# A change to a kernel

A Trainium2 kernel in raw Bass for eight cores. Each change is traced through the code before it is run; then its result is given, and at the end why.

## The inputs

From the reference program:

~~~python
D_MODEL = 1024
BATCH = 8
SEQ = 2048
DEPTH = 1
DEC_BATCH = 128
DEC_SEQ = 8
PAST_LEN = 16384
PAGE_SIZE = 128
D_A = D_MODEL
D_B = D_MODEL
K_A = 3
K_B = 31
PLE_DIM = 256
EPS = 1e-6
LN_EPS = 1e-5
SPLITS = [D_A, 2 * D_A, 3 * D_A, 4 * D_A,
          4 * D_A + D_B, 4 * D_A + 2 * D_B, 4 * D_A + 3 * D_B,
          4 * D_A + 3 * D_B + D_MODEL]
D_IN = 4 * D_A + 3 * D_B + 2 * D_MODEL
kernel_name = "hybrid_shortconv_conformer_conv_decoder_step"
def setup_inputs(seed: int = 0) -> dict:
    key = jax.random.key(seed)
    ks = jax.random.split(key, 24)
    f32 = jnp.float32
    def nrm(k, shape, scale):
        return jax.random.normal(k, shape, f32) * scale
    return {
        "x_prompt": nrm(ks[0], (BATCH, SEQ, D_MODEL), 1.0),
        "x_sample": nrm(ks[1], (DEC_BATCH, DEC_SEQ, D_MODEL), 1.0),
        "state_conv_a": nrm(ks[2], (DEPTH, DEC_BATCH, K_A - 1, D_A), 1.0),
        "state_conv_b": nrm(ks[3], (DEPTH, DEC_BATCH, K_B - 1, D_B), 0.5),
        "p_prompt": nrm(ks[4], (DEPTH, BATCH, SEQ, PLE_DIM), 1.0),
        "p_sample": nrm(ks[5], (DEPTH, DEC_BATCH, DEC_SEQ, PLE_DIM), 1.0),
        "g_mix": 1.0 + nrm(ks[6], (DEPTH, D_MODEL), 0.02),
        "w_in": nrm(ks[7], (DEPTH, D_MODEL, D_IN), D_MODEL ** -0.5),
        "w_conv_a": nrm(ks[8], (DEPTH, K_A, D_A), K_A ** -0.5),
        "w_out_a": nrm(ks[9], (DEPTH, D_A, D_MODEL), D_A ** -0.5),
        "w_conv_b": nrm(ks[10], (DEPTH, K_B, D_B), K_B ** -0.5),
        "b_conv_b": nrm(ks[11], (DEPTH, D_B), 0.02),
        "ln_g": 1.0 + nrm(ks[12], (DEPTH, D_B), 0.02),
        "ln_b": nrm(ks[13], (DEPTH, D_B), 0.02),
        "w_out_b": nrm(ks[14], (DEPTH, D_B, D_MODEL), D_B ** -0.5),
        "w_o": nrm(ks[15], (DEPTH, D_MODEL, D_MODEL), D_MODEL ** -0.5),
        "w_pe": nrm(ks[16], (DEPTH, PLE_DIM, D_MODEL), PLE_DIM ** -0.5),
        "g_ple": 1.0 + nrm(ks[17], (DEPTH, D_MODEL), 0.02),
        "w_pg": nrm(ks[18], (DEPTH, D_MODEL, D_MODEL), D_MODEL ** -0.5),
        "g_final": 1.0 + nrm(ks[19], (D_MODEL,), 0.02),
    }
~~~

## The kernel

This version passes the check below. Parts that the changes do not touch are left out, as marked.

~~~python
import collections
import contextlib
import numpy as np
import concourse.bass as bass
import concourse.mybir as mybir
from concourse.bass_utils import run_bass_kernel_spmd
F32 = mybir.dt.float32
BF16 = mybir.dt.bfloat16
AF = mybir.ActivationFunctionType
ALU = mybir.AluOpType
D = 1024
NCH = 8
# ... lines 13 to 37 left out
def unit_order():
    units = []
    for b in range(len(BLOCKS)):
        o = [("bg", 0), ("bv", 0), ("bg", 1), ("bv", 1)]
        for j in range(NCH):
            o += [("ah", j), ("ac", j), ("az", j), ("ab", j)]
# ... lines 44 to 56 left out
WCOL = dict(bg=5, bv=4, ah=2, ac=1, az=3, ab=0, ga=7, zb=6, gb=8)
# ... lines 58 to 101 left out
def x_order():
    o = []
    for b, blk in enumerate(BLOCKS):
        o += [("next", n) for n in FIRST[b]]
        o.append(("own", blk["g0"]))
        for t in range(blk["nt"]):
            if t + 1 < blk["nt"] and not (b == 0 and t == 6):
                o.append(("own", blk["g0"] + t + 1))
            if b == 0 and t == 5:
                o += [("next", 7), ("own", 7), ("next", 8)]
# ... lines 112 to 147 left out
COUNTERS = (
    ["bg", "bv", "ah", "ac", "az", "ab", "ga", "oa", "zb", "gb", "ob"]
    + ["turned", "conv", "lnsum", "proj", "turn", "emb", "gate"]
# ... lines 151 to 173 left out
def build_program():
# ... lines 175 to 199 left out
    with contextlib.ExitStack() as st:
# ... lines 201 to 274 left out
        unit_done = dict(bg=s.bg, bv=s.bv, ah=s.ah, ac=s.ac, az=s.az, ab=s.ab, ga=s.ga, oa=s.oa, zb=s.zb, gb=s.gb,
                         ob=s.ob)
        unit_out = dict(bg=s.e_bg, bv=s.e_bv, ah=s.e_ah, ac=s.sext, az=s.e_az, ab=s.e_ab, ga=s.e_ga, oa=s.e_oa,
# ... lines 278 to 317 left out
        def tensor_program(e):
# ... lines 319 to 324 left out
            def slot_free(t):
# ... lines 326 to 329 left out
                elif t - n >= NSLOT[b]:
                    ob, okind, oj = UNITS[t - NSLOT[b]]
                    pe.wait_ge(unit_out[okind], unit_count(ob, okind, oj))
                elif b == 1:
# ... lines 334 to 345 left out
            def from_u(b, kind, j, ready=None):
                t = UPOS[b, kind, j]
                w = weights(t)
                slot_free(t)
                for lo, hi in columns(0):
                    if b == 0:
                        pe.wait_ge(s.ut, 8)
                    else:
                        for n in range(lo // 128, hi // 128):
                            pe.wait_ge(s_und[n % 2], 16 * (n // 2 + 1))
                    for k in range(NCH):
                        if ready and lo == 512 and k == 3:
                            ready()
                        if ready and lo == 512 and k == 5:
                            weights(t + 1)
                        if ready and lo == 512 and k == 6:
                            slot_free(t + 1)
                        if b == 1 and lo == 512 and k == 7:
                            pe.wait_ge(s.und0, 16 * 5)
                            if NU < t <= NU + 6 * NCH:
                                emptied(t - 1)
                            if t == NU + 6 * NCH + 1:
                                pe.wait_ge(s.t1, 16)
                            for n in range(NCH):
                                mm(sf(kind, j), w[:, 128 * n:128 * n + 128], uT[:, n, NP:TM], n == 0, n == 7)
                        i = mm(pf(b, kind, j, lo, hi), w[:, 128 * k:128 * k + 128], uT[:, k, lo:hi], k == 0, k == 7)
                i.then_inc(unit_done[kind], 1)
# ... lines 373 to 382 left out
            def conv_ready(b, j):
# ... lines 384 to 392 left out
                elif j > 0:
# ... lines 394 to 398 left out
            def conv(b, j):
                v = j % 2
                at, step, extra = CONV_AT[b]
                conv_ready(b, j)
                for r in range(16):
                    for q in range(4):
                        g = 16 * q + r
                        i = mm(psf[32 * q:32 * q + 32, at + step * r:at + step * r + extra + NCOL],
                               wcv[v][0:96, 32 * g:32 * g + 32],
                               R[v][0:96, g * W + NSEQ - extra:g * W + NSEQ + NCOL], True, True, (0, 32 * q))
                i.then_inc(s.conv, 1)
# ... lines 410 to 435 left out
                    fill(6)
                turn(5)
                fill(2)
                part(0, 0, 512).then_inc(s.bg, 1)
                turn(6)
                part(1, 0, 512).then_inc(s.bv, 1)
                turn(7)
                part(0, 512, 768)
                part(1, 512, 768)
                part(0, 768, 1024).then_inc(s.bg, 1)
                part(1, 768, 1024).then_inc(s.bv, 1)
                part(2, 0, 512).then_inc(s.bg, 1)
                part(2, 512, 1024).then_inc(s.bg, 1)
                part(3, 0, 512).then_inc(s.bv, 1)
                part(3, 512, 1024).then_inc(s.bv, 1)
            def norm_sums(b):
                TQ = (NP + BLOCKS[b]["ns"]) // 4
                pe.wait_ge(s.csum, 8 * b + 8)
                pe.wait_ge(s.csumsq, 7 * b + 7)
                for q in range(4):
                    for bank, src in ((6, accs), (7, accq)):
                        i = mm(ps[32 * q:32 * q + 32, bank, 0:TQ], onesq[:], src[:, TQ * q:TQ * q + TQ], True, True,
                               (0, 32 * q))
                i.then_inc(s.lnsum, 1)
            def pair_free(b, kind, t):
                before = pair_before(b, kind, t)
                if before is not None:
                    okind, ot = before
                    if okind == "T":
                        pe.wait_ge(s.u2c, 2 * b + 2)
                    else:
                        pe.wait_ge(pair_out[okind], BLOCKS[b]["g0"] + ot + 1)
            def proj(b, t):
                pair_free(b, "A", t)
                p = pair_of(b, "A", t)
                for k in range(NCH):
                    pe.wait_ge(s.m, 8 * b + k + 1)
                    pe.wait_ge(s_wo[k], 16 * (b + 1))
                    for h in range(2):
                        i = mm(ps[:, p + h, :], mT[:, k, 128 * t:128 * t + 128], wo_t[k][:, 512 * h:512 * h + 512],
                               k == 0, k == 7)
                i.then_inc(s.proj, 1)
            def embed(b, t):
                pair_free(b, "pe", t)
                p = pair_of(b, "pe", t)
                pe.wait_ge(s.pt, 16 * (b + 1))
                for q in range(2):
                    pe.wait_ge(s_we[q], 16 * (b + 1))
                    for h in range(2):
                        i = mm(ps[:, p + h, :], pT[:, q, 128 * t:128 * t + 128], wpe_t[q][:, 512 * h:512 * h + 512],
                               q == 0, q == 1)
                i.then_inc(s.emb, 1)
            def gate(b, t):
                pair_free(b, "pg", t)
                p = pair_of(b, "pg", t)
                if t < 2:
                    pe.wait_ge(s.u2c, 2 * b + t + 1)
                else:
                    pe.wait_ge(s_u2d[t % 3], 16 * TURNS[b, t])
                closing = b == 1 and t == 8
                order = [(k, h) for h in range(2) for k in range(NCH)] if closing else \
                    [(k, h) for k in range(NCH) for h in range(2)]
                for k, h in order:
                    pe.wait_ge(s.wscaled, 8 * b + k + 1)
                    i = mm(ps[:, p + h, :], u2T[t % 3][:, k, :], wpg_t[k][:, 512 * h:512 * h + 512], k == 0, k == 7)
                    if closing and k == 7:
                        i.then_inc(s.gate, 1)
                if not closing:
                    i.then_inc(s.gate, 1)
            def turn_tile(b, t):
                pe.wait_ge(s.xbf, XBF[b, t])
                for k in range(NCH):
                    i = e.transpose(out=psb[:, pair_of(b, "T", 0) + t, 128 * k:128 * k + 128],
                                    in_=xb[t][:, 128 * k:128 * k + 128], identity=idb[:])
                i.then_inc(s.turn, 1)
            for b, blk in enumerate(BLOCKS):
                if b == 0:
                    head()
                else:
                    for j in range(2):
# ... lines 516 to 539 stand in the diff
                for kind, j in (u[1:] for u in UNITS[b * NU + 6 * NCH:(b + 1) * NU]):
                    if kind in ("oa", "ob"):
                        from_y(b, kind, j)
                    else:
                        from_u(b, kind, j)
                    if kind == "ga" and j == 0:
                        norm_sums(b)
                pe.wait_ge(s.lnv, 6 * (b + 1))
                proj(b, 0)
                pe.wait_ge(s.e_oa, 8 * b + 8)
                pe.wait_ge(s.e_gb, 8 * b + 8)
                proj(b, 1)
                pe.wait_ge(s.e_ob, 8 * b + 8)
                turn_tile(b, 0)
                for kind, t in PAIRS[b][3:]:
                    if kind == "A":
                        proj(b, t)
                    elif kind == "pe":
                        embed(b, t)
                    else:
                        gate(b, t)
                        if t == 0:
                            turn_tile(b, 1)
        def scalar_program(e):
            ac = Engine(e)
            def square_rows(kind, i, src, col, n=D, dst=junk):
                ac.wait_ge(s.squared, SQPOS[kind, i])
                e.activation(out=dst[:, 0:n], in_=src, func=AF.Square, scale=0.0625 if kind == "a" else 0.03125,
                             accum_out=ssq[:, col:col + 1]).then_inc(s.squared, 1)
            def head_tanh(j, h):
                n = 2 * j + h + 1
                ac.wait_ge(s.bg, n)
                dst = t_gate if j == 0 else t_sq
                bank = HEAD_BANK["bg", j][h]
                e.activation(out=dst[:, 512 * h:512 * h + 512], in_=ps[:, bank, :], func=AF.Tanh,
                             scale=0.5).then_inc(s.e_bg, 1)
            def glu_tanh(b, j):
                c, T = 8 * b + j, NP + BLOCKS[b]["ns"]
                ac.wait_ge(s.bg, c + 3)
                if b == 1 and j == 0:
                    ac.wait_ge(s.eadd, 7)
                ac.wait_ge(s.e_bv, c + 2)
                e.activation(out=t_gate[:, 0:T], in_=pf(b, "bg", j, 0, T), func=AF.Tanh, scale=0.5).then_inc(s.e_bg, 1)
            def conv_halo(b, j):
                c, v = 8 * b + j, j % 2
                if b == 0:
                    ac.wait_ge(s.tt, c + 1)
                    e.copy(out=halo_t[:, j, :, :], in_=tt[v][:, :, W - 2:W]).then_inc(s.vkept, 1)
                else:
                    ac.wait_ge(s.vkept, j + 1)
                    if j >= 2:
                        ac.wait_ge(s_rr[v], 192 * (c // 2))
                    else:
                        ac.wait_ge(s.proj, 8)
                    e.copy(out=tt[v][:, :, NSEQ:NSEQ + 2], in_=halo_t[:, j, :, :]).then_inc(s.vhalo, 1)
            def sample_history(j):
                v = j % 2
                ac.wait_ge(s_vh[v], 16 * (j // 2 + 1))
                ac.wait_ge(s_rr[v], 192 * ((8 + j) // 2 + 1))
                e.activation(out=R[v][0:96, :].rearrange("p (g w) -> p g w", w=W)[:, :, 0:NSEQ],
                             in_=RS[v][0:96, :].rearrange("p (g n) -> p g n", n=NSEQ), func=AF.Copy,
                             scale=2.0).then_inc(s.vhist, 1)
            def square_conv(b, j):
                c, T = 8 * b + j, NP + BLOCKS[b]["ns"]
                ac.wait_ge(s.t2, c + 1)
                if b == 1:
                    ac.wait_ge(s.csamp, j + 1)
                if j == 0:
                    dst = accq
                    if b == 0:
                        ac.wait_ge(s.ut, 8)
                    else:
                        ac.wait_ge(s.xnn, 9)
                        ac.wait_ge(s.und0, 16 * 5)
                        ac.wait_ge(s.und1, 16 * 4)
                else:
                    dst = t_sq
                    ac.wait_ge(s.csumsq, 7 * b + j - 1)
                    ac.wait_ge(s.e_bv, 4)
                    if b == 1:
# ... lines 620 to 661 left out
            def merge_gate(b, kind, j):
# ... lines 663 to 665 left out
                    dst = tmp[0]
                    if j == 0:
                        ac.wait_ge(s.e_bv, 8 * b + 10)
                    else:
                        ac.wait_ge(s.e_oa, 8 * b + j)
                else:
                    dst = tmp[closing_tmp(kind, j)]
                    p = CLOSING.index((kind, j))
                    if p == 0:
                        ac.wait_ge(s.e_oa, 8 * b + 3)
                    elif p < 4:
                        ac.wait_ge(s.yb, 8 * b + [0, 7, 8, 6][p])
                    else:
                        okind, oj = CLOSING[p - 4]
                        ac.wait_ge(s.e_oa if okind == "ga" else s.m, 8 * b + oj + 1)
                e.activation(out=dst[:, 0:T], in_=pf(b, kind, j, 0, T), func=AF.Tanh, scale=0.5).then_inc(
                    unit_out[kind], 1)
            def norm_gate(b, j):
                c, T = 8 * b + j, NP + BLOCKS[b]["ns"]
                ac.wait_ge(s.zb, c + 1)
                if j == 0:
                    ac.wait_ge(s.sext, 8 * b + 8)
                elif j < 3:
                    ac.wait_ge(s.ya, 8 * b + 8)
                else:
                    ac.wait_ge(s.yb, 8 * b + j - 2)
                e.activation(out=tmp[1 + j % 3][:, 0:T], in_=pf(b, "zb", j, 0, T), func=AF.Silu).then_inc(s.e_zb, 1)
            def norm_silu(b, j):
                T, tx = NP + BLOCKS[b]["ns"], tmp[5 - j % 2]
                ac.wait_ge(s.nadd, 8 * b + j + 1)
                e.activation(out=tx[:, 0:T], in_=tx[:, 0:T], func=AF.Silu, scale=vcol(V_LNG, j),
                             bias=vcol(V_LNB, j)).then_inc(s.ynorm, 1)
            def scale_gate_rows(b, k):
                ac.wait_ge(s_wp[k], 16 * (b + 1))
                e.activation(out=wpg_t[k], in_=wpg_t[k], func=AF.Copy, scale=vcol(V_GPLE, k)).then_inc(s.wscaled, 1)
            def rows_bf16(b, t):
                g = BLOCKS[b]["g0"] + t
                ac.wait_ge(s.hres, g + 1)
                if t in (2, 3):
                    ac.wait_ge(s.turn, 2 * b + t - 1)
                elif t > 3:
                    ac.wait_ge(s_u2d[(t - 2) % 3], 16 * TURNS[b, t - 2])
                e.copy(out=xb[t % 2], in_=Abuf[t % 3]).then_inc(s.xbf, 1)
            def gate_tanh(b, t, h=None):
                g, p = BLOCKS[b]["g0"] + t, pair_of(b, "pg", t)
                lo, hi = (0, D) if h is None else (512 * h, 512 * h + 512)
                ac.wait_ge(s.gate, g + 1 + (h or 0))
                ac.wait_ge(s.ars, g + 1)
                if t >= 3:
                    ac.wait_ge(s.yout, g - 2)
                else:
                    ac.wait_ge(s.m, 8 * b + 8)
                e.activation(out=Bbuf[t % 3][:, lo:hi], in_=psf[:, 512 * p + lo:512 * p + hi], func=AF.Tanh,
                             scale=rsd[:, COL_A + g:COL_A + g + 1]).then_inc(s.gtanh, 1)
            def next_squares(n, ahead=False):
                k, there = x_slot("next", n)
                ac.wait_ge(s_xs[k], there)
                square_rows("n", n, xs[k], COL_N + n, dst=xb[1] if ahead else junk)
            def row_root(g):
                ac.wait_ge(s.squared, SQPOS["b", g] + 1)
                if g == 16:
                    ac.wait_ge(s.zero, 2)
                e.activation(out=rsd[:, COL_B + g:COL_B + g + 1], in_=ssq[:, COL_B + g:COL_B + g + 1], func=AF.Sqrt,
                             bias=epsc[:, 0:1]).then_inc(s.broot, 1)
            e.dma_start(out=identf, in_=ident_d).then_inc(s.identf, 16)
            ac.wait_ge(s.zero, 1)
            e.activation(out=ssq[:, 63:64], in_=epsc[:, 0:1], func=AF.Square)
            for t in range(8):
                ac.wait_ge(s_xh[t], 16)
                square_rows("h", t, cbuf[:, t, 0:D], COL_HEAD + t)
            head_tanh(0, 0)
            head_tanh(0, 1)
            head_tanh(1, 0)
            head_tanh(1, 1)
            for b, blk in enumerate(BLOCKS):
                nt, g0 = blk["nt"], blk["g0"]
                if b == 1:
                    glu_tanh(b, 0)
                    conv_halo(b, 0)
                    glu_tanh(b, 1)
# ... lines 746 to 753 stand in the diff
                        conv_halo(b, j)
                    if b == 0 and j == 1:
                        square_conv(b, 0)
# ... lines 757 to 762 stand in the diff
                    if b == 1 and j > 0:
                        square_conv(b, j)
                    if j + 2 < NCH:
                        glu_tanh(b, j + 2)
                        if b == 1:
# ... lines 768 to 774 stand in the diff
                merge_gate(b, "ga", 0)
                norm_gate(b, 0)
                norm_gate(b, 1)
                merge_gate(b, "ga", 1)
                norm_silu(b, 0)
                norm_gate(b, 2)
                norm_silu(b, 1)
                merge_gate(b, "ga", 2)
                norm_silu(b, 2)
                for j in range(3, NCH):
                    norm_gate(b, j)
                    norm_silu(b, j)
                for j in range(NCH):
                    if j >= 3:
                        merge_gate(b, "ga", j)
                    merge_gate(b, "gb", j)
                    if j >= 4:
                        scale_gate_rows(b, 2 * j - 8)
                        scale_gate_rows(b, 2 * j - 7)
                for n in FIRST[b]:
                    next_squares(n, True)
                def row_squares(t):
                    ac.wait_ge(s.eadd, g0 + t + 1)
                    square_rows("b", g0 + t, Bbuf[t % 3], COL_B + g0 + t)
                def own_squares(t):
                    square_rows("a", g0 + t, Abuf[t % 3], COL_A + g0 + t)
                rows_bf16(b, 0)
                if b == 0:
                    own_squares(0)
                    rows_bf16(b, 1)
                    next_squares(2)
                    for t in range(1, 5):
                        gate_tanh(b, t - 1)
                        own_squares(t)
                        next_squares(t + 2)
                        rows_bf16(b, t + 1)
                        row_squares(t - 1)
                    gate_tanh(b, 4)
                    own_squares(5)
                    next_squares(7)
                    rows_bf16(b, 6)
                    row_squares(4)
                    next_squares(8)
                    rows_bf16(b, 7)
                    gate_tanh(b, 5)
                    own_squares(6)
                    own_squares(7)
                    gate_tanh(b, 6)
                    row_squares(5)
                    gate_tanh(b, 7)
                    row_squares(6)
                    row_squares(7)
                    continue
                for t in range(nt):
                    if t > 0:
                        gate_tanh(b, t - 1)
                    if t + 1 == nt:
                        ac.wait_ge(s.hres, g0 + nt)
                    own_squares(t)
                    if t + 2 < nt:
                        rows_bf16(b, t + 1)
                    if t + 1 == nt:
                        gate_tanh(b, t, 0)
                        gate_tanh(b, t, 1)
                    if t > 0:
                        row_squares(t - 1)
                t = nt - 1
                if b == 1:
                    row_root(g0 + t - 1)
                    for h in range(2):
                        ac.wait_ge(s.eadd, g0 + nt + h)
                        square_rows("b", g0 + t + h, Bbuf[t % 3][:, 512 * h:512 * h + 512], COL_B + g0 + t + h, 512)
                    row_root(g0 + t)
                    ac.wait_ge(s.yout, g0 + nt + 1)
                    e.dma_start(out=y_d[NTOK - 128:NTOK, 512:1024], in_=ybuf[t % 3][:, 512:1024]).then_inc(s.yh1, 16)
        def vector_program(e):
            dv = Engine(e)
            def head_value(j, h):
                n = 2 * j + h + 1
                dv.wait_ge(s.bv, n)
# ... lines 855 to 912 left out
            def short_gate(b, j):
                c, T = 8 * b + j, NP + BLOCKS[b]["ns"]
                dv.wait_ge(s.ab, c + 1)
                dv.wait_ge(s.e_az, c + 1)
                i = e.tensor_tensor(out=t_z[:, 0:NP], in0=pf(b, "ab", j, 0, NP), in1=t_z[:, 0:NP], op=ALU.mult)
                if b == 1:
                    i = e.tensor_tensor(out=t_z[:, NP:T], in0=sf("ab", j), in1=t_z[:, NP:T], op=ALU.mult)
                i.then_inc(s.e_ab, 1)
            def taps(b, j, ks):
# ... lines 922 to 925 left out
                for k in ks:
# ... lines 927 to 930 left out
                    elif c > 0:
# ... lines 932 to 947 left out
            def conv_out(b, j):
                c = 8 * b + j
                dv.wait_ge(s.conv, c + 1)
                if c > 0:
                    dv.wait_ge(s.t2, c)
                zv = t_Z[:, 0:NP].rearrange("p (h b r c) -> p b r h c", h=NPH, b=2, r=16)
                at, step, extra = CONV_AT[b]
                cp = psf[:, at:at + 16 * step].rearrange("p (r n) -> p r n", n=step)
                for n in range(2):
                    o = extra + 32 * n
                    i = e.transpose(out=zv[:, n], in_=cp[:, :, o:o + 32].rearrange("p r (h c) -> p r h c", c=2))
                if b == 1:
                    if j > 0:
                        dv.wait_ge(s.csamp, j)
                    else:
                        dv.wait_ge(s.gate, 8)
                        dv.wait_ge(s.squared, SQPOS["b", 7] + 1)
                    i = e.transpose(out=Zs[:, 0:512].rearrange("p (h r c) -> p r h c", h=16, r=16),
                                    in_=cp[:, :, 0:32].rearrange("p r (h c) -> p r h c", c=2))
                i.then_inc(s.t1, 1)
            def conv_turn(b, j):
                c = 8 * b + j
                dv.wait_ge(s.t1, c + 1)
                if b == 1:
                    dv.wait_ge(s.proj, 8)
                    for i in range(3):
                        dv.wait_ge(s_yd[i], 16 * stores_before(1, i))
                e.transpose(out=cbuf[:, j, 0:NP], in_=t_Z[:, 0:NP]).then_inc(s.t2, 1)
# ... lines 976 to 1064 left out
            def last_rows_bf16():
                g, p = 16, pair_of(1, "A", 8)
                k, there = x_slot("own", g)
# ... lines 1068 to 1076 left out
            def residual(b, t):
                g, p = BLOCKS[b]["g0"] + t, pair_of(b, "A", t)
                k, there = x_slot("own", g)
# ... lines 1080 to 1092 left out
                dv.wait_ge(s.gtanh, g + 1 + (h or 0))
                e.scalar_tensor_tensor(out=B[:, lo:hi], in0=B[:, lo:hi], scalar=1.0,
                                       in1=psf[:, 512 * p + lo:512 * p + hi], op0=ALU.add,
                                       op1=ALU.mult).then_inc(s.emul, 1)
            def embedded(b, t, h=None):
                g = BLOCKS[b]["g0"] + t
                A, B = Abuf[t % 3], Bbuf[t % 3]
                lo, hi = (0, D) if h is None else (512 * h, 512 * h + 512)
                dv.wait_ge(s.emul, g + 1 + (h or 0))
                e.scalar_tensor_tensor(out=B[:, lo:hi], in0=B[:, lo:hi], scalar=0.5, in1=A[:, lo:hi], op0=ALU.mult,
                                       op1=ALU.add).then_inc(s.eadd, 1)
            def row_reciprocal(g):
                dv.wait_ge(s.broot, g - 14)
                e.reciprocal(out=rsd[:, COL_B + g:COL_B + g + 1], in_=rsd[:, COL_B + g:COL_B + g + 1]).then_inc(s.brs, 1)
            def out_rows(b, t, h=None):
                g = BLOCKS[b]["g0"] + t
                lo, hi = (0, D) if h is None else (512 * h, 512 * h + 512)
                dv.wait_ge(s.brs, g + 1)
                dv.wait_ge(s.gfin, 16 * (b + 1))
                before = stores_before(b, t)
                if before > 0:
                    dv.wait_ge(s_yd[t % 3], 16 * before)
                if t < 3:
                    dv.wait_ge(s.ob, 8 * b + 8)
                e.scalar_tensor_tensor(out=ybuf[t % 3][:, lo:hi], in0=Bbuf[t % 3][:, lo:hi],
                                       scalar=rsd[:, COL_B + g:COL_B + g + 1], in1=gfin[:, lo:hi], op0=ALU.mult,
                                       op1=ALU.mult).then_inc(s.yout, 1)
            def next_rows(n):
                k, there = x_slot("next", n)
                dv.wait_ge(s.nrs, n + 1)
                dv.wait_ge(s.gmix, 16)
                dv.wait_ge(s_xs[k], there)
                if n >= 2:
                    dv.wait_ge(s_und[n % 2], 16 * (n // 2))
                else:
                    dv.wait_ge(s.nadd, 8)
                e.scalar_tensor_tensor(out=xn[n % 2], in0=xs[k], scalar=rsd[:, COL_N + n:COL_N + n + 1], in1=gmixb,
                                       op0=ALU.mult, op1=ALU.mult).then_inc(s.xnn, 1)
            e.memset(mhalf[:], -0.5)
            e.memset(epsc[:], EPS)
            e.memset(Zv[:, 0:512], 0.0).then_inc(s.zero, 1)
            e.memset(onesq[:], 1.0 / D)
            e.memset(halo_s[:], 0.0)
            for v in range(2):
                e.memset(tt[v][:, :, 0:NSEQ + 2], 0.0)
            dv.wait_ge(s.identf, 16)
            e.tensor_copy(out=idb[:], in_=identf).then_inc(s.ident, 1)
            dv.wait_ge(s.vecs, 16)
            e.tensor_scalar(out=vecs[:, V_B2:V_B2 + 8], in0=vecs[:, V_B2:V_B2 + 8], scalar1=2.0, scalar2=None,
                            op0=ALU.mult).then_inc(s.init, 1)
            def head_scale(t):
                dv.wait_ge(s_xh[t], 16)
                dv.wait_ge(s.hrs, t + 1)
                if t >= 4:
                    dv.wait_ge(s.turned, t - 3)
                e.tensor_scalar(out=xh[t % 4], in0=cbuf[:, t, 0:D], scalar1=rsd[:, COL_HEAD + t:COL_HEAD + t + 1],
                                scalar2=None, op0=ALU.mult).then_inc(s.xn, 1)
            def head_turned(t):
                dv.wait_ge(s.turned, t + 1)
                e.tensor_tensor(
                    out=uT[:, :, 128 * t:128 * t + 128],
                    in0=psb[:, 6 + t % 2, :].rearrange("p (k t) -> p k t", t=128),
                    in1=vecs[:, V_GMIX:V_GMIX + 8].unsqueeze(2).to_broadcast([128, NCH, 128]),
                    op=ALU.mult).then_inc(s.ut, 1)
            head_scale(0)
            head_scale(1)
            for t in range(8):
                head_turned(t)
                if t + 2 < 8:
                    head_scale(t + 2)
            head_value(0, 0)
            head_value(0, 1)
            by_phases(0, 0)
            head_value(1, 0)
            head_value(1, 1)
            by_phases(0, 1)
            for b, blk in enumerate(BLOCKS):
                nt, g0 = blk["nt"], blk["g0"]
                if b == 1:
                    for j in range(2):
# ... lines 1173 to 1186 stand in the diff
                        sample_conv_out(7)
                    taps(b, j, [0, 1])
                    if b == 1 and j == 7:
# ... lines 1190 to 1196 stand in the diff
                        sample_conv_out(j)
                    taps(b, j, [2])
                    short_gate(b, j)
                    short_out(b, j)
# ... lines 1201 to 1206 stand in the diff
                        norm_sums(b, j)
                    if j + 2 < NCH:
                        glu_value(b, j + 2)
                        by_phases(b, j + 2)
                norm_factors(b)
                merged(b, "oa", 0)
                norm(b, 0)
                norm(b, 1)
                if b == 1:
                    merged(b, "oa", 1)
                norm_out(b, 0)
                if b == 0:
                    merged(b, "oa", 1)
                norm(b, 2)
                norm_out(b, 1)
                merged(b, "oa", 2)
                for j in range(2, NCH):
                    if j + 1 < NCH:
                        norm(b, j + 1)
                    norm_out(b, j)
                for j in range(NCH):
                    if j >= 3:
                        merged(b, "oa", j)
                    merged(b, "ob", j)
                for n in FIRST[b][:1]:
                    next_rows(n)
                residual(b, 0)
                for n in FIRST[b][1:]:
                    next_rows(n)
                tile_turned(b, 0)
                residual(b, 1)
                tile_turned(b, 1)
                if b == 0:
                    next_rows(2)
                    for t in range(1, 5):
                        gated(b, t - 1)
                        residual(b, t + 1)
                        embedded(b, t - 1)
                        next_rows(t + 2)
                        out_rows(b, t - 1)
                    gated(b, 4)
                    residual(b, 6)
                    embedded(b, 4)
                    next_rows(7)
                    residual(b, 7)
                    out_rows(b, 4)
                    next_rows(8)
                    gated(b, 5)
                    embedded(b, 5)
                    gated(b, 6)
                    embedded(b, 6)
                    out_rows(b, 5)
                    gated(b, 7)
                    embedded(b, 7)
                    out_rows(b, 6)
                    out_rows(b, 7)
                    continue
                for t in range(1, nt - 1):
                    gated(b, t - 1)
                    if t + 2 < nt:
                        residual(b, t + 1)
                    else:
                        last_rows_bf16()
                    embedded(b, t - 1)
                    if t + 2 == nt:
                        residual(b, t + 1)
                    out_rows(b, t - 1)
                gated(b, nt - 2)
                embedded(b, nt - 2)
                t = nt - 1
                if b == 1:
                    for h in range(2):
                        gated(b, t, h)
                        embedded(b, t, h)
                    row_reciprocal(g0 + t - 1)
                    out_rows(b, t - 1)
                    c0 = COL_B + g0 + t
                    dv.wait_ge(s.squared, SQPOS["b", g0 + nt] + 1)
                    e.tensor_tensor(out=ssq[:, c0:c0 + 1], in0=ssq[:, c0:c0 + 1], in1=ssq[:, c0 + 1:c0 + 2],
                                    op=ALU.add).then_inc(s.zero, 1)
# ... lines 1287 to 1289 left out
        def gpsimd_program(e):
# ... lines 1291 to 1308 left out
            def conv_weight(b, j):
                c, v = 8 * b + j, j % 2
                if j >= 2:
                    po.wait_ge(s.conv, c - 1)
                elif b == 1:
                    po.wait_ge(s.proj, 8)
                e.dma_start(out=wcv[v][0:96, :], in_=w_cv[j, :, :]).then_inc(s_cw[v], 16)
            def sample_history(j):
                v = j % 2
                if j >= 2:
                    po.wait_ge(s.vhist, j - 1)
                else:
                    po.wait_ge(s.proj, 8)
                e.dma_start(out=RS[v][0:96, :], in_=sb_d[j, :, :]).then_inc(s_vh[v], 16)
# ... lines 1323 to 1348 left out
            def resident(b, n):
                po.wait_ge(s.conv, 8 * b + 8)
# ... lines 1351 to 1354 left out
                elif n < 16:
# ... lines 1356 to 1372 left out
            for b, blk in enumerate(BLOCKS):
                nt, g0, n0 = blk["nt"], blk["g0"], b * NU
                nres = 0
                for t in range(n0, n0 + NU):
# ... lines 1377 to 1390 left out
                    if kind == "ah" and 0 < j < 7:
                        conv_weight(b, j + 1)
                        if b == 1:
                            sample_history(j + 1)
# ... lines 1395 to 1402 left out
                if b == 0:
# ... lines 1404 to 1413 left out
                    sample_history(0)
                    inv_root("b", 6, COL_B + 6, s.brs)
                    conv_weight(1, 1)
                    sample_history(1)
# ... lines 1418 to 1423 left out
        def sync_program(e):
# ... lines 1425 to 1428 left out
            def x_load(i):
                what, n = XORDER[i]
                k = i % NXS
                if i >= NXS:
                    owhat, on = XORDER[i - NXS]
                    if owhat == "own":
# ... lines 1435 to 1445 left out
            def shifted(b, j):
# ... lines 1447 to 1452 left out
                if j >= 2:
                    sp.wait_ge(s.conv, c - 1)
                elif b == 1:
# ... lines 1456 to 1640 left out
~~~

## The check

Each version is built for the chip and then run in the instruction-level simulator with its race detector on. The run must end, and the outputs must be finite and agree with the reference within bounds. A version can fail by a data race, a semaphore race, a deadlock, NaN or inf, wrong values, a read of memory that it has not written, or a refusal by the build. The simulator fills memory that was never written with NaN and refuses most reads of bytes that still belong to an earlier tile.

## Change 1, to the kernel above

~~~diff
--- before.py
+++ after.py
@@ -516,24 +516,28 @@
                         from_u(b, "bg", j)
                         from_u(b, "bv", j)
                 for j in range(NCH):
-                    after_ah = j if b == 1 and j > 0 or 1 < j < 7 else 0 if b == 0 and j == 1 else None
+                    after_ah = j if (b == 1 and j > 0 or j > 1) and j < 7 else 0 if b == 0 and j == 1 else None
                     own = lambda: conv_ready(b, j)
                     if after_ah is None:
                         from_u(b, "ah", j)
                     else:
                         from_u(b, "ah", j, lambda: conv_ready(b, after_ah))
                         conv(b, after_ah)
-                    if (b, j) == (0, 7):
+                    if j == 7:
                         from_u(b, "ac", j, own)
                         conv(b, 7)
                     else:
                         from_u(b, "ac", j)
-                    if (b, j) in ((1, 0), (0, 1)):
+                    if (b, j) == (0, 1):
                         from_u(b, "az", j, own)
                         conv(b, j)
                     else:
                         from_u(b, "az", j)
-                    from_u(b, "ab", j)
+                    if (b, j) == (1, 0):
+                        from_u(b, "ab", j, own)
+                        conv(b, j)
+                    else:
+                        from_u(b, "ab", j)
                     if j + 2 < NCH:
                         from_u(b, "bg", j + 2)
                         from_u(b, "bv", j + 2)
@@ -746,8 +750,8 @@
                     conv_halo(b, 1)
                 for j in range(NCH):
                     short_in(b, j)
-                    if b == 1 and j == 0:
-                        sample_history(0)
+                    if b == 1 and j == 7:
+                        sample_history(7)
                     if b == 0 and j < 2:
                         conv_halo(b, j)
                     elif b == 0 and j + 1 < NCH:
@@ -757,6 +761,8 @@
                     if b == 0 and 1 < j < 7:
                         square_conv(b, j)
                     short_shift(b, j)
+                    if b == 1 and j == 0:
+                        sample_history(0)
                     short_gate(b, j)
                     if b == 0 and j in (1, 7):
                         square_conv(b, j)
@@ -768,7 +774,7 @@
                             if j == 0:
                                 square_conv(b, 0)
                             conv_halo(b, j + 2)
-                    if b == 1 and j + 1 < NCH:
+                    if b == 1 and j < 6:
                         sample_history(j + 1)
                     if b == 0 and j == 6:
                         conv_halo(b, 7)
@@ -1173,14 +1179,14 @@
                         glu_value(b, j)
                         by_phases(b, j)
                 for j in range(NCH):
-                    if b == 1 and j > 0 or 1 < j < 7:
+                    if (b == 1 and j > 0 or j > 1) and j < 7:
                         conv_out(b, j)
                         conv_turn(b, j)
                     elif j == 1:
                         conv_out(b, 0)
                         conv_turn(b, 0)
                     short_in(b, j)
-                    if b == 0 and j == 7:
+                    if j == 7:
                         conv_out(b, j)
                         conv_turn(b, j)
                     if b == 1 and j == 7:
@@ -1190,7 +1196,7 @@
                         norm_sums(b, 7)
                     if b == 0 and j > 0:
                         norm_sums(b, j - (j == 1))
-                    if (b, j) in ((1, 0), (0, 1)):
+                    if (b, j) == (0, 1):
                         conv_out(b, j)
                         conv_turn(b, j)
                     elif b == 1 and j < 7:
@@ -1201,6 +1207,8 @@
                     if b == 0 and j == 1:
                         norm_sums(b, 1)
                     if b == 1 and j == 0:
+                        conv_out(1, 0)
+                        conv_turn(1, 0)
                         sample_conv_out(0)
                         norm_sums(b, 0)
                     if b == 1 and 0 < j < 7:
~~~

### Trace

1. The hunks, in order.
   - Tensor program: `after_ah` loses block 1, j = 7. The `j == 7` branch now runs conv(1,7) after "ac". The (1,0) case moves from "az" to "ab". Touched: s.conv, the CONV_AT banks, unit slots, sf.
   - Scalar, first hunk: `sample_history(7)` sits after `short_in(1,7)`, and the j = 0 call leaves that place. Touched: R, RS, s.vhist.
   - Scalar, second hunk: `sample_history(0)` now follows `short_shift(1,0)`.
   - Scalar, third hunk: the bound `j + 1 < NCH` becomes `j < 6`.
   - Vector, first hunk: conv_out and conv_turn at the top of the loop stop at j = 6. The j = 7 pair moves after `short_in` for both blocks. Touched: t_Z, Zs, cbuf, s.t1, s.t2.
   - Vector, second hunk: `if (b, j) in ((1, 0), (0, 1))` becomes `if (b, j) == (0, 1)`, with an `elif b == 1 and j < 7` kept below it.
   - Vector, third hunk: `conv_out(1, 0)` and `conv_turn(1, 0)` are added before the existing `sample_conv_out(0)`.

2. Tensor order in block 1. At j = 0, `(b == 1 and j > 0 or j > 1) and j < 7` is false and the fallback gives None, so "ah", "ac" and "az" are plain, and "ab" carries `own`, followed by conv(1,0). At j = 3 the value is 3, so conv(1,3) follows "ah". At j = 7 it is None, so conv(1,7) follows "ac". Each of the eight convs is issued once and in order, so s.conv ends at 16. In block 0, j = 1 gives 0, j = 2..6 give j, and j = 7 gives None, all as before.

3. The lambda `own` captures b and j by name. It is called inside `from_u` in the same trip, so it sees the current values. This closes on the spot.

4. Scalar counts in block 1. `sample_history(0)` runs at j = 0 after short_shift. At the ends of trips j = 0..5 the calls are 1..6. At j = 7 the call is 7, after `short_in`. That is eight calls in ascending order, so s.vhist ends at 8. The GpSimd side waits `po.wait_ge(s.vhist, j - 1)` before refilling RS; for j = 7 that is 6, which the earlier calls give. The count closes.

5. Could `sample_history(7)` come too late for the tensor engine? conv_ready(1,7) is now reached inside "ac" 7. The scalar engine must get past `short_in(1,7)` to raise vhist. If that function waited for s.ac at 16, a cycle would exist. The body of `short_in`, like that of conv_ready, is left out, so this stays undecided.

6. Could the moved "ab" unit of j = 0 wait on something behind conv(1,0)? Inside its second column range it waits `slot_free(t + 1)`, and t + 1 is the "bg" unit of j = 2. That wait needs an older unit's drain. NSLOT is left out, but the drains of units up to "az" 0 come from earlier work on the scalar and vector queues. Whether the vector queue really reaches that work depends on its own order, traced next.

7. Vector, block 1, j = 0, before the change. The lines from 1193 are `if (b, j) in ((1, 0), (0, 1)):`, then conv_out, conv_turn, then `elif b == 1 and j < 7:` whose body is the next printed line, `sample_conv_out(j)`. For (1,0) the first arm is taken, so the elif arm is skipped. The only sample call of that trip is the later one under `if b == 1 and j == 0:`.

8. Vector, same trip, after the change. `(1, 0) == (0, 1)` is false. The elif test `b == 1 and j < 7` is true for j = 0. So `sample_conv_out(0)` runs there, before `taps(b, j, [2])`, `short_gate` and `short_out`. Only later come conv_out(1,0), conv_turn(1,0) and a second `sample_conv_out(0)`. The function is therefore called twice for j = 0, the first time ahead of the transposes that produce its input. For j = 1..6 the elif call still follows the conv_out at the top of the trip, as before.

9. What does the premature call need? conv_out with b = 1 writes Zs with `i = e.transpose(out=Zs[:, 0:512]...` and ends with `i.then_inc(s.t1, 1)`. Its protection of Zs for j > 0 is `dv.wait_ge(s.csamp, j)`, so s.csamp is the count that says the sample part of Zs was consumed. The consumer is thus sample_conv_out. The Trainium skill's VectorE page says that DRAIN does not make a same-engine read after write safe, so a reader of Zs needs a wait on the completion of that transpose. The sibling reader, conv_turn, has exactly `dv.wait_ge(s.t1, c + 1)`. For c = 8 the value is 9.

10. Value of s.t1 at the premature call. Block 0 gives eight increments: conv_out 0 and 1 in trip j = 1, then 2..6 at the top, then 7 after short_in. The ninth is conv_out(1,0), which stands later on the same vector queue. If the first `sample_conv_out(0)` waits for s.t1 at 9, the vector engine waits for its own later instruction. No other printed engine increments s.t1.

11. Follow that to the other engines. With the vector queue stopped before `short_gate(1,0)`, s.e_ab does not rise for block 1, conv_out(1,0) is never issued, and the tensor engine stops soon after on drains that vector owes. Nothing restarts the vector queue.

12. The alternative is that sample_conv_out relies on conv_turn's earlier wait and carries none on s.t1. Its body is left out. Then the early call would read Zs before block 1 fills it, and raise s.csamp twice for j = 0. The count would run one ahead, so conv_out(1,1), which waits for csamp at 1, would no longer wait for the true consumer, and `ac.wait_ge(s.csamp, j + 1)` in square_conv would pass early. That would be a race or wrong values. No version of the body makes the duplicate harmless on the printed lines.

13. The rest of the vector hunks. At j = 7 of block 1, `short_in`, conv_out(7), conv_turn(7) and `sample_conv_out(7)` follow in that order, so that trip closes: the transposes precede the sample call. For block 0, j = 7 takes the same lines as before.

14. Weighing. The tensor and scalar counts balance, with step 5 unresolved. The certain fault is the extra `sample_conv_out(0)` of step 8, placed ahead of its producer on one in-order queue. The wait that the read of Zs calls for is on s.t1 at 9, which only later vector work supplies, so the first failure to expect is a hang. A race or wrong sample values would follow only if that wait is absent.

Verdict before the run: it deadlocks (chance of passing: 3 in 100).

### Result

The version deadlocked.

~~~text
DeadlockException: Deadlock detected!
simulate(): machine quiescent with 5 timeline(s) still parked — deadlock:
  Core 0: DVE waits for an instruction of its own.
  Core 0: DVE is stuck at I-7495 (EventSemaphore, just before kernel.py:984): s_t1 (Sem148) is 8 and must be >= 9. DVE I-7515 (StreamTranspose, kernel.py:971) would add 1, but comes 20 instructions after this wait, on the same engine; 7 more instructions would add to it.
  Core 0: PL is stuck at I-8600 (EventSemaphore, just before kernel.py:1306): s_bg (Sem100) is 12 and must be >= 13. PE I-3023 (Matmult, kernel.py:322) would add 1, but comes 9 instructions after I-3014, where PE is stuck; 5 more instructions would add to it.
  Core 0: SP is stuck at I-9229 (EventSemaphore, just before kernel.py:1469): s_tt (Sem143) is 10 and must be >= 11. DVE I-7539 (StreamTranspose, kernel.py:905) would add 1, but comes 44 instructions after I-7495, where DVE is stuck; 5 more instructions would add to it.
  Core 0: ACT is stuck at I-6403 (EventSemaphore, just before kernel.py:586): s_bg (Sem100) is 12 and must be >= 13. PE I-3023 (Matmult, kernel.py:322) would add 1, but comes 9 instructions after I-3014, where PE is stuck; 5 more instructions would add to it.
  Core 0: PE is stuck at I-3014 (EventSemaphore, just before kernel.py:322): s_e_ab (Sem145) is 8 and must be >= 9. DVE I-7506 (TensorTensor, kernel.py:925) would add 1, but comes 11 instructions after I-7495, where DVE is stuck; 7 more instructions would add to it.
~~~

## Trying a fix

Steps 8 to 10 hold: at line 984 DVE wants s_t1 at 9 and has 8, while its own transpose at line 971 comes 20 instructions later. The elif must exclude j = 0, leaving that trip only its later sample_conv_out(0).

~~~diff
--- before.py
+++ after.py
@@ -1200,5 +1200,5 @@
                         conv_out(b, j)
                         conv_turn(b, j)
-                    elif b == 1 and j < 7:
+                    elif b == 1 and 0 < j < 7:
                         sample_conv_out(j)
                     taps(b, j, [2])
~~~

Each j of block 1 then has one sample_conv_out after its conv_out, and short_gate(1,0) can raise s.e_ab to 9 before conv_out(1,0) is needed. Counts of s.t1 and s.csamp close at 16 and, likely, 8. The risk is a second fault: the later conv_out(1,0) carries waits that earlier vector work may have leaned on, and short_in(1,7) or conv_ready may wait in a cycle. The matching positions make a pass more likely. Chance of passing: 77 in 100.

The patched version passed the check.

The patch cures the fault. The run confirms that `sample_conv_out(0)` after `conv_turn(1, 0)` suffices and that neither the later `conv_out(1, 0)` nor the moves at j = 7 deadlock or race in the simulator; the patched version was not run on a chip. No part of the change is given up, and the printed lines show no other place to mend. The moves passed together, so none is proven alone.

## Why change 1 failed

The rule, from the message and the code, is that an engine cannot pass a wait that only its own later instruction meets. Before the change the first arm `if (b, j) in ((1, 0), (0, 1)):` took (1, 0) and so kept it out of the elif. A chip would hang too: DVE is strict FIFO by the Trainium skill's TensorE page, and the semaphore could not reach its count (not run).

The trace in hindsight. The forecast was right. Step 8 decided it, by taking (1, 0) through the new test into the elif arm; steps 9 and 10 gave the s.t1 count. Step 10 left the wait conditional, because the body of `sample_conv_out` is left out; the message puts a wait on s.t1 at 9 just before line 984, 20 instructions ahead of the Zs transpose of `conv_out(1, 0)`, and the patched version, which lacks only the early call, passes. That the wait stands in `sample_conv_out` is inferred from this, since its lines are not printed; with it the alternative in step 12 falls away. Step 11 named s.e_ab, and the message shows PE stuck on it. Step 5's doubt about `short_in(1,7)` and step 6's about `slot_free` rested on left-out lines; the patched version keeps both moves, so neither deadlocks there. Step 1 is loose where it says that the j = 7 pair moves for both blocks: block 0 already had it after `short_in`, as step 13 says.

To carry over. When a case is taken out of an `if` that has an `elif` below it, test the removed pair against the elif, and check whether the call it now reaches waits for work issued later on the same engine.
